# A change to a kernel

A Trainium2 kernel in Tile. Each change is traced through the code before it is run; then its result is given, and at the end why.

## The inputs

From the reference program:

~~~python
D_MODEL = 2048
BATCH = 1
SEQ = 256
DEPTH = 1
NSA_HEADS = 8
NSA_KV_HEADS = 2
NSA_GROUP = NSA_HEADS // NSA_KV_HEADS
HEAD_DIM = 128
NSA_DIM = NSA_HEADS * HEAD_DIM
NSA_KV_DIM = NSA_KV_HEADS * HEAD_DIM
CMP_BLOCK = 32
CMP_STRIDE = 16
SEL_BLOCK = 64
SEL_TOPK = 16
WINDOW = 512
WIN_Q_BLOCK = 128
SEL_Q_BLOCK = 64
ROPE_THETA = 10000.0
FORCE_SCORE = 1e9
DN_HEADS = 8
DN_HEAD_DIM = 128
DN_DIM = DN_HEADS * DN_HEAD_DIM
DN_CHUNK = 64
CONV_K = 4
D_FF = -(-(8 * D_MODEL) // (3 * 256)) * 256
NORM_EPS = 1e-6
NEG_INF = -1e30
IN_SPLITS = (NSA_DIM, 6 * NSA_KV_DIM, 3 * NSA_HEADS, 3 * DN_DIM, DN_DIM, DN_HEADS, DN_HEADS, 2 * D_MODEL)
N_IN = sum(IN_SPLITS)
kernel_name = 'hybrid_nsa_gdn_block'
_drawn_inputs = setup_inputs
def setup_inputs(seed: int = 0) -> dict:
    key = jax.random.key(seed)
    ks = jax.random.split(key, 24)
    def nrm(k, shape, fan_in):
        return jax.random.normal(k, shape, jnp.float32) * fan_in ** -0.5
    def gain(k, shape):
        return 1.0 + 0.02 * jax.random.normal(k, shape, jnp.float32)
    dt = jnp.exp(jax.random.uniform(ks[5], (DEPTH, DN_HEADS), jnp.float32, math.log(1e-3), math.log(1e-1)))
    return {
        'x': jax.random.normal(ks[0], (BATCH, SEQ, D_MODEL), jnp.float32),
        'norm1_w': gain(ks[1], (DEPTH, D_MODEL)),
        'w_in': nrm(ks[2], (DEPTH, D_MODEL, N_IN), D_MODEL),
        'conv_w': nrm(ks[3], (DEPTH, CONV_K, 1, 3 * DN_DIM), CONV_K),
        'a_log': jnp.log(jax.random.uniform(ks[4], (DEPTH, DN_HEADS), jnp.float32, 1.0, 16.0)),
        'dt_bias': dt + jnp.log(-jnp.expm1(-dt)),
        'dn_norm_w': gain(ks[6], (DEPTH, DN_HEAD_DIM)),
        'cmp_pe_k': 0.02 * jax.random.normal(ks[7], (DEPTH, CMP_BLOCK, HEAD_DIM), jnp.float32),
        'cmp_w1_k': nrm(ks[8], (DEPTH, CMP_BLOCK * HEAD_DIM, HEAD_DIM), CMP_BLOCK * HEAD_DIM),
        'cmp_w2_k': nrm(ks[9], (DEPTH, HEAD_DIM, HEAD_DIM), HEAD_DIM),
        'cmp_pe_v': 0.02 * jax.random.normal(ks[10], (DEPTH, CMP_BLOCK, HEAD_DIM), jnp.float32),
        'cmp_w1_v': nrm(ks[11], (DEPTH, CMP_BLOCK * HEAD_DIM, HEAD_DIM), CMP_BLOCK * HEAD_DIM),
        'cmp_w2_v': nrm(ks[12], (DEPTH, HEAD_DIM, HEAD_DIM), HEAD_DIM),
        'w_up_nsa': nrm(ks[13], (DEPTH, NSA_DIM, D_MODEL), NSA_DIM),
        'w_up_dn': nrm(ks[14], (DEPTH, DN_DIM, D_MODEL), DN_DIM),
        'w_o': nrm(ks[15], (DEPTH, D_MODEL, D_MODEL), D_MODEL),
        'norm2_w': gain(ks[16], (DEPTH, D_MODEL)),
        'w_ffn_gate': nrm(ks[17], (DEPTH, D_MODEL, D_FF), D_MODEL),
        'w_ffn_up': nrm(ks[18], (DEPTH, D_MODEL, D_FF), D_MODEL),
        'w_ffn_down': nrm(ks[19], (DEPTH, D_FF, D_MODEL), D_FF),
        'norm_f_w': gain(ks[20], (D_MODEL,)),
    }
def setup_inputs(seed=0):
    import zlib
    import numpy as np
    out = dict(_drawn_inputs(seed))
    spreads = {}
    factors = {'norm1_w': 4.38,
     'dn_norm_w': 8.0,
     'cmp_pe_k': 64.0,
     'cmp_pe_v': 64.0,
     'norm2_w': 13.811,
     'norm_f_w': 8.253}
    for name, (base, spread) in spreads.items():
        noise = np.random.default_rng([zlib.crc32(name.encode()), seed]).standard_normal(out[name].shape)
        drawn = base * np.exp(spread * noise) if base else spread * noise
        out[name] = __import__('jax').numpy.asarray(drawn.astype(out[name].dtype))
    for name, factor in factors.items():
        out[name] = (out[name] * factor).astype(out[name].dtype)
    return out
~~~

## The kernel

This version passes the check below. Parts that the changes do not touch are left out, as marked.

~~~python
import math
from contextlib import ExitStack
import concourse.bass as bass
import concourse.tile as tile
from concourse import mybir
F32 = mybir.dt.float32
F32R = mybir.dt.float32r
I32 = mybir.dt.int32
AF = mybir.ActivationFunctionType
OP = mybir.AluOpType
AX = mybir.AxisListType
P = 128
D = 2048
S = 256
# ... lines 15 to 20 stand in the diff
NEG = -1e30
SCALE = 128 ** -0.5
ZAB_W = [354, 354, 356]
CONSTS = [("ident", 128), ("utri", 128), ("offmask", 128), ("cm", 128), ("sel", 60), ("cmpm", 30),
          ("anyv", 2), ("rc", 256), ("rs", 256)]
SMALLS = [("cw", 96), ("n2", 16), ("pek", 32), ("pev", 32), ("w2k", 128), ("w2v", 128),
          ("dnw", 128), ("alog", 8), ("dtb", 8)]
def offsets(table):
    o, d = 0, {}
    for n, w in table:
        d[n] = (o, w)
        o += w
    return d, o
class Arena:
    def __init__(self):
        self.segs = {}
    def add(self, name, t, n):
        self.segs[name] = (t, [(0, n)])
    def idle(self, name, n):
        return self.segs[name][1] == [(0, n)]
    def drop(self, name, n):
        t, free = self.segs.pop(name)
        assert free == [(0, n)], (name, free)
    def alloc(self, shape, segs="m", p=P):
        n = math.prod(shape)
        n = (n + 7) // 8 * 8
        for s in segs:
            if s not in self.segs:
                continue
            t, free = self.segs[s]
            for i, (o, m) in enumerate(free):
                if m >= n:
                    free[i:i + 1] = [(o + n, m - n)] if m > n else []
                    return Buf(self, s, o, n, t[:p, o:o + math.prod(shape)], shape)
        raise MemoryError(f"arena: {shape} {n}: {[(k, v[1]) for k, v in self.segs.items()]}")
class Buf:
    def __init__(self, arena, seg, o, n, ap, shape):
        self.arena, self.seg, self.o, self.n = arena, seg, o, n
        if len(shape) == 2:
            ap = ap.rearrange("p (a b) -> p a b", b=shape[1])
        elif len(shape) == 3:
            ap = ap.rearrange("p (a b c) -> p a b c", b=shape[1], c=shape[2])
# ... lines 63 to 65 left out
    def free(self):
        f = self.arena.segs[self.seg][1]
        f.append((self.o, self.n))
# ... lines 69 to 75 left out
class Kern:
# ... lines 77 to 80 left out
    def nm(self, s):
        self.uid += 1
        return f"{s}{self.uid}"
    def add(self, gen, lane=0):
        self.lanes[lane].append(gen)
    def pump(self):
        for q in self.lanes:
            while q:
                try:
                    next(q[0])
                    break
                except StopIteration:
                    q.pop(0)
    def drain(self):
        while any(self.lanes):
            self.pump()
    def load(self, src, w, nk=4, parts=None):
        nc = self.nc
        raw = self.wp.tile([P, 2048], F32, tag="raw", bufs=3, name=self.nm("raw"))
        rv = raw[:, :nk * w].rearrange("p (k n) -> p k n", n=w)
        if parts:
            for i, (k0, k1) in enumerate(parts):
                self.on_load(k0, k1)
                (nc.scalar if i < 2 else nc.sync).dma_start(rv[:, k0:k1, :], src[:, k0:k1, :])
        else:
            nc.sync.dma_start(rv, src)
        return rv
    def split_one(self, rv, w, h, ahead):
        nc = self.nc
        hi = self.wp.tile([P, 1024], F32R, tag="hi", bufs=self.NH, name=self.nm("hi"))
        lo = self.wp.tile([P, 1088], F32R, tag="lo", bufs=self.NH, name=self.nm("lo"))
        hv = hi[:, :2 * w].rearrange("p (k n) -> p k n", n=w)
        lv = lo[:, :2 * w].rearrange("p (k n) -> p k n", n=w)
        with self.tc.high_priority(offset=self.HP):
            for k in range(2):
                self.pin(nc.scalar.activation(hv[:, k, :], rv[:, 2 * h + k, :], AF.Copy))
                ahead(2 * h + k)
                self.pin(nc.vector.tensor_tensor(lv[:, k, :], rv[:, 2 * h + k, :], hv[:, k, :].bitcast(F32), op=OP.subtract))
        return hv, lv
    def split(self, rv, w, h, o=0):
        nc = self.nc
        m = rv.shape[1] // 2
        hi = self.wp.tile([P, 1024], F32R, tag="hi", bufs=self.NH, name=self.nm("hi"))
        lo = self.wp.tile([P, 1088], F32R, tag="lo", bufs=self.NH, name=self.nm("lo"))
        hv = hi[:, :m * w].rearrange("p (k n) -> p k n", n=w)
        lv = lo[:, o:o + m * w].rearrange("p (k n) -> p k n", n=w)
        with self.tc.high_priority(offset=self.HP):
            nc.scalar.activation(hv, rv[:, m * h:m * h + m, :], AF.Copy)
            nc.vector.tensor_tensor(lv, rv[:, m * h:m * h + m, :], hv.bitcast(F32), op=OP.subtract)
        return hv, lv
    def group(self, srcs, acts, w=512, t_outer=False):
        if t_outer:
            ps = [self.aux("mm")[:], self.aux("mm")[:]]
        else:
            bank = self.pmain.tile([P, 2, 512], F32, tag="mm", name=self.nm("mm"))
            ps = [bank[:, t, :] for t in range(2)]
        n = len(srcs)
        tail = []
        for c, src in enumerate(srcs):
            rv = self.load(src, w)
            for h in range(2):
                hv, lv = self.split(rv, w, h)
                parts = []
                for k in range(2):
                    i = c * 4 + h * 2 + k
                    parts.append((w, acts(i), hv, lv, k, i == 0, i == 4 * n - 1))
                if t_outer and 2 * c + h >= 2 * n - 3:
                    tail += parts
                else:
                    for part in parts:
                        for t in range(2):
                            self.nat_mm(ps[t], t, *part)
                self.pump()
        for t in range(2):
            for part in tail:
                self.nat_mm(ps[t], t, *part)
        return ps
    def pair(self, srcs, acts, ws, first):
        bank = self.pmain.tile([P, 2, 512], F32, tag="mm", name=self.nm("mm"))
        ps = [[self.aux("mm")[:], self.aux("mm")[:]], [bank[:, t, :] for t in range(2)]]
        n = len(srcs[0])
        for c in range(n):
            for g in range(2):
                w, lead = ws[g], c == 0 and g == 0
                rv = self.load(srcs[g][c], w, parts=[(0, 1), (1, 2), (2, 4)] if lead else None)
                if g == (c == 0) and c + 1 < n:
                    first.load(c + 1)
                for h in range(2):
                    if lead:
                        hv, lv = self.split_one(rv, w, h, first.prep0)
                    else:
                        if g == 0:
                            first.prep(c, h)
                        hv, lv = self.split(rv, w, h)
                    for k in range(2):
                        i = c * 4 + h * 2 + k
                        for t in range(2):
                            self.nat_mm(ps[g][t], t, w, acts(i), hv, lv, k, i == 0, i == 4 * n - 1)
                    self.pump()
        return ps
    def group_t(self, srcs, acts, out=None):
        nc = self.nc
        ps = self.pmain.tile([P, 2, 512], F32, tag="mm", name=self.nm("mm"))[:, :, 0:256]
        n = len(srcs)
        for c, src in enumerate(srcs):
            rv = self.load(src, 256, nk=8)
            for h in range(2):
                hv, lv = self.split(rv, 256, h, 16 * self.nudge)
                self.nudge = False
                for p in range(3):
                    for k in range(4):
                        a = acts(c * 8 + h * 4 + k)
                        for f in range(2):
                            nc.tensor.matmul(ps[:, f], (hv, hv, lv)[p][:, k, f * P:f * P + P], a[:, p % 2, :],
                                             start=c + h + p + k == 0, stop=c == n - 1 and h + p + k == 6,
                                             skip_group_check=True)
                self.pump()
        if out is None:
            return ps
        nc.scalar.activation(out, ps, AF.Copy)
        return out
    def four(self, pool, tag, name, room, o):
        t = pool.tile([P, 4 * 2048 + room], F32R, tag=tag, name=name)
        return [t[:, o + 2048 * i:o + 2048 * (i + 1)].rearrange("p (l k n) -> p l k n", l=2, k=4) for i in range(4)]
    def hilo(self, out, v):
        self.hilo2(out[:, 0], out[:, 1], v)
    def hilo2(self, hi, lo, v):
        self.pin(self.nc.scalar.activation(hi, v, AF.Copy))
        self.nc.vector.tensor_tensor(lo, v, hi.bitcast(F32), op=OP.subtract)
    def nat_mm(self, ps, t, w, a, hv, lv, k, begin, last):
        nc = self.nc
        o = ps[:, :w]
        sl = slice(t * P, (t + 1) * P)
        nc.tensor.matmul(o, a[:, 0, sl], hv[:, k, :], start=begin, stop=False)
        nc.tensor.matmul(o, a[:, 0, sl], lv[:, k, :], start=False, stop=False)
        nc.tensor.matmul(o, a[:, 1, sl], hv[:, k, :], start=False, stop=last)
    def small(self, shape, name, dt=F32, bufs=None):
        kw = {} if bufs is None else dict(tag=name, bufs=bufs)
        tl = self.sp.tile([P] + list(shape), dt, name=self.nm(name), **kw)
        return tl
    def rsqrt(self, v, shape, tag):
        nc = self.nc
        y = self.small(shape, tag + "_y", bufs=2)
        u = self.small(shape, tag + "_u", bufs=2)
        nc.vector.tensor_scalar(y[:].bitcast(I32), v.bitcast(I32), -0.5, float(0x5F3759DF), op0=OP.mult, op1=OP.add)
        for _ in range(3):
# ... lines 227 to 230 left out
    def pin(self, ins):
        return self.tc.keep_in_program_order(ins)
    def aux(self, name="aux"):
        return self.paux.tile([P, 512], F32, tag="aux", bufs=3, name=self.nm(name))
    @staticmethod
    def v4(bank, b=128):
        return bank[:, :].rearrange("p (a b) -> p a b", b=b)
    def bc(self, col, n):
        a = col.shape[1]
        return col.unsqueeze(2).to_broadcast([P, a, n])
    def dn_small(self, ab):
        nc, V = self.nc, self.nc.vector
# ... lines 243 to 245 left out
        T = lambda n: self.small(sh, n)
        x, ax, e, den, s, z, q, r, g = [T("dn" + c) for c in "xaedszqrg"]
        eb = T("eb")
        nc.scalar.activation(eb[:], b, AF.Exp, scale=-1.0)
        V.tensor_scalar(eb[:], eb[:], 1.0, None, op0=OP.add)
        self.beta = T("beta")
        V.reciprocal(self.beta[:], eb[:])
        nega = self.small([8], "nega")
# ... lines 254 to 256 left out
        nc.scalar.activation(e[:], ax[:], AF.Exp, scale=-1.0)
        V.tensor_scalar(den[:], e[:], 2.0, None, op0=OP.add)
        V.reciprocal(den[:], den[:])
# ... lines 260 to 269 left out
        for _ in range(5):
            yield
        bank = self.aux("gcb")
        self.pin(nc.tensor.matmul(bank[:, :16], self.cs["utri"], g[:].rearrange("p a b -> p (a b)"), start=True, stop=True))
# ... lines 274 to 276 left out
        gbank = self.aux("gcT")
        nc.tensor.matmul(gbank[:16, :128], g[:].rearrange("p a b -> p (a b)"), self.cs["utri"], start=True, stop=True)
# ... lines 279 to 286 left out
        self.kd = self.small([8], "kd")
        self.brk = T("brk")
        yield
        for _ in range(3):
# ... lines 291 to 299 left out
        for _ in range(6):
            yield
        order = [(t, hg) for t in range(2) for hg in range(2)]
# ... lines 303 to 321 left out
        V = self.nc.vector
# ... lines 323 to 328 left out
        nc, V = self.nc, self.nc.vector
# ... lines 330 to 342 left out
        nc, V = self.nc, self.nc.vector
# ... lines 344 to 371 left out
        for _ in range(3):
# ... lines 373 to 385 left out
    def solve(self):
        nc, V = self.nc, self.nc.vector
# ... lines 388 to 391 left out
        bank = self.aux("bT")
# ... lines 393 to 396 left out
        for blk in range(4):
# ... lines 398 to 404 left out
        for b in range(4):
            sl = slice(32 * b, 32 * b + 32)
            nc.gpsimd.dma_start(scr[b].rearrange("h j i -> j h i"), self.MT[sl, :, sl])
        nc.gpsimd.dma_start(Lb[:64], scr[:].rearrange("b h j i -> (b h) j i"))
        self.D = ar.alloc([16, 128], "wm")
# ... lines 410 to 430 left out
        for b, sl in enumerate(diag):
            nc.gpsimd.dma_start(self.D[sl, :, sl], scrT[16 * b:16 * b + 16].rearrange("h i c -> i h c"))
        for _ in range(2):
# ... lines 434 to 436 left out
        for b, sl in enumerate(diag):
# ... lines 438 to 441 left out
        for _ in range(6):
            yield
    def prep_v(self, pre, cT, hg):
        nc, V = self.nc, self.nc.vector
        yield from self.conv_taps(pre, cT, 16 + hg * 4)
        for _ in range(2):
# ... lines 448 to 461 left out
        nc, V = self.nc, self.nc.vector
# ... lines 463 to 479 left out
        for _ in range(3):
# ... lines 481 to 490 left out
        for _ in range(2):
            yield
    def dn_main(self):
        nc, V = self.nc, self.nc.vector
# ... lines 495 to 537 left out
        def mm(lhs, rhs, name):
# ... lines 539 to 545 left out
        vn, St, o, tmp = {}, {}, {}, {}
# ... lines 547 to 610 left out
        nc, V = self.nc, self.nc.vector
# ... lines 612 to 626 left out
        nc, V = self.nc, self.nc.vector
        hs = slice(hg * 4, hg * 4 + 4)
        bank = self.aux("oT")
# ... lines 630 to 637 left out
        nc.scalar.activation(oh, bv, AF.Copy, scale=self.dnwc[:])
        V.scalar_tensor_tensor(ol, bv, self.dnwc[:], oh.bitcast(F32), op0=OP.mult, op1=OP.subtract)
        o.free()
    def rope(self, x):
        V = self.nc.vector
        t = self.ar.alloc([2, 256], "my")
        lo, hi = slice(0, 64), slice(64, 128)
        c, s = (self.cs[n].unsqueeze(1).to_broadcast([P, 2, 256]) for n in ("rc", "rs"))
        self.pin(V.tensor_tensor(t[lo], x[hi], s[hi], op=OP.mult))
        self.pin(V.tensor_tensor(t[hi], x[lo], s[lo], op=OP.mult))
        yield
        self.pin(V.tensor_tensor(x.ap, x.ap, c, op=OP.mult))
        self.pin(V.tensor_tensor(x.ap, x.ap, t.ap, op=OP.add))
        t.free()
        yield
    def nsa_kv(self):
        nc, V = self.nc, self.nc.vector
# ... lines 655 to 658 left out
        zt = self.xy.tile([P, ZW], F32R, tag="z", name="zkh")
# ... lines 660 to 685 left out
        for kind in range(2):
            bank = self.paux.tile([P, 512], F32, tag="acc", bufs=1, name=self.nm("hid"))
            for u in range(2):
                rv = self.load(self.t["w1"][kind * 2 + u], 512)
                for h in range(2):
                    hv, lv = self.split(rv, 512, h)
                    for k in range(2):
                        for q in range(2):
                            p = u * 8 + h * 4 + k * 2 + q
                            lhs = KH[:, kind, p:p + 67 * 16 + 1:16]
                            cs = slice(q * 256, q * 256 + 256)
# ... lines 697 to 719 left out
            if kind == 0:
                nc.tensor.matmul(bank[:, :30], self.sm["w2k"], y[:], start=True, stop=True)
                bv = bank[:, :30].rearrange("p (h c) -> p h c", h=2)
                hi, lo = zk[:, 0, :, 256:271], zk[:, 1, :, 256:271]
# ... lines 724 to 736 left out
    def nsa_q(self):
        nc, V = self.nc, self.nc.vector
# ... lines 739 to 792 left out
        def cmp_softmax(t, kvh):
            s = sc[t, kvh]
            sv = s[:, :, 0:15]
# ... lines 796 to 804 left out
            hi = pw[:, :, 0:64].rearrange("p j (a n) -> p j a n", a=2)[:, :, :, 0:15]
# ... lines 806 to 814 left out
        def transp(t, h, s):
            nb = t + 1
            bank = self.aux("pt")
            bv = self.v4(bank)
            for br in range(2):
                for kb in range(nb):
                    nc.tensor.transpose(bv[:, br * nb + kb, :], s[:, br, kb * P:(kb + 1) * P], self.cs["ident"])
            pt = ar.alloc([2 * nb, 128])
            nc.scalar.activation(pt.ap, bv[:, 0:2 * nb, :], AF.Copy)
            s.free()
            return pt
        def values(t, h, pt):
            kvh, nb, j = h // 4, t + 1, h % 4
            if j == 0:
                self.ob = self.paux.tile([P, 512], F32, tag="acc", bufs=1, name=self.nm("oacc"))
# ... lines 830 to 836 left out
        def cmp_values(t, kvh):
            ov = self.v4(self.ob)
            nc.tensor.matmul(self.ob[:], self.vcs[:96, kvh * 128:kvh * 128 + 128], self.pT[kvh][:96], start=False, stop=True, skip_group_check=True)
            if self.onsa is None:
                self.ar.drop("x", 4096)
                self.onsa = self.xy.tile([P, XW[0]], F32R, tag="x", name="onsa")[:, 48:].rearrange("p (l k n) -> p l k n", l=2, k=8)
            oh = self.onsa[:, 0, kvh * 4:kvh * 4 + 4, t * P:(t + 1) * P]
            ol = self.onsa[:, 1, kvh * 4:kvh * 4 + 4, t * P:(t + 1) * P]
            nc.scalar.activation(oh, ov, AF.Copy)
            V.tensor_tensor(ol, ov, oh.bitcast(F32), op=OP.subtract)
        heads = [(t, h) for t in range(2) for h in range(8)]
        ss, pts = {}, {}
        for i in range(len(heads) + 5):
# ... lines 850 to 868 left out
            for _ in range(2):
# ... lines 870 to 872 left out
    def build(self):
        ctx, tc, nc, t = self.ctx, self.tc, self.nc, self.t
        V = nc.vector
        self.NH = 3
        self.nudge = False
        self.HP = 600
        self.wp = ctx.enter_context(tc.tile_pool(name="wp", bufs=3))
        self.cp = ctx.enter_context(tc.tile_pool(name="cp", bufs=1))
        self.sp = ctx.enter_context(tc.tile_pool(name="sp", bufs=1))
        self.hp = ctx.enter_context(tc.tile_pool(name="hp", bufs=1))
        self.xy = ctx.enter_context(tc.tile_pool(name="xy", bufs=1))
        self.dram = ctx.enter_context(tc.tile_pool(name="dram", bufs=1, space=bass.MemoryType.DRAM))
        self.pmain = ctx.enter_context(tc.tile_pool(name="pmain", bufs=2, space=bass.MemoryType.PSUM))
        self.paux = ctx.enter_context(tc.tile_pool(name="paux", bufs=1, space=bass.MemoryType.PSUM))
# ... lines 887 to 890 left out
        self.cs = {n: ct[:, o:o + w] for n, (o, w) in co.items()}
# ... lines 892 to 895 left out
        nc.scalar.activation(warm[:], self.ones[:], AF.Copy)
        n1 = self.cp.tile([P, 16], F32, name="n1t")
        nc.sync.dma_start(n1[:], t["n1"])
        idle = self.aux("idle")
        for _ in range(9):
            self.pin(nc.tensor.matmul(idle[:, :128], self.ones[:, 0:1].to_broadcast([P, P]), self.ones[:, 1:2].to_broadcast([P, P]), start=True, stop=True))
        actx = ExitStack()
        MAIN = 12288
        ap_ = actx.enter_context(tc.tile_pool(name="arena", bufs=1))
        self.ar = Arena()
        main = ap_.tile([P, MAIN], F32, name="main")
        xs = self.xy.tile([P, XW[0]], F32, tag="x", name="xs")
        ys = self.xy.tile([P, XW[1]], F32, tag="y", name="ys")
        self.ar.add("m", main, MAIN)
        self.ar.add("x", xs, 4096)
        self.ar.add("y", ys, 4096)
        zs_ = self.xy.tile([P, ZW], F32, tag="z", name="zsg")
        ws_ = self.xy.tile([P, 4096], F32, tag="w", name="wsg")
        self.ar.add("z", zs_, ZW)
# ... lines 915 to 918 left out
        self.cq = self.small([2, 8], "cq")
# ... lines 920 to 922 left out
        hh = self.four(self.hp, "a", "hh", 16, 0)
        class First:
            def load(_, c):
                if c:
                    nc.sync.dma_start(xT[:, 4 * c:4 * c + 4, :], t["xT"][:, 4 * c:4 * c + 4, :])
            def part(_, k0, k1):
                nc.sync.dma_start(xT[:, k0:k1, :], t["xT"][:, k0:k1, :])
            def prep0(_, k):
                nw, hi, lo = n1[:, k:k + 1], hh[0][:, 0, k, :], hh[0][:, 1, k, :]
                self.pin(V.tensor_scalar(hi, xT[:, k, :], nw, None, op0=OP.mult))
                self.pin(V.scalar_tensor_tensor(lo, xT[:, k, :], nw, hi.bitcast(F32), op0=OP.mult, op1=OP.subtract))
            def prep(_, c, h):
                with tc.high_priority(offset=self.HP):
                    for k in (2 * h, 2 * h + 1):
                        kt = 4 * c + k
                        nw = n1[:, kt:kt + 1]
                        nc.scalar.activation(hh[c][:, 0, k, :], xT[:, kt, :], AF.Copy, scale=nw)
                        V.scalar_tensor_tensor(hh[c][:, 1, k, :], xT[:, kt, :], nw, hh[c][:, 0, k, :].bitcast(F32), op0=OP.mult, op1=OP.subtract)
        first = First()
        self.on_load = first.part
        hact = lambda k: hh[k // 4][:, :, k % 4, :]
        def norm_factor(ss, name):
            v = self.small([2], name + "v")
            V.tensor_scalar(v[:], ss, 1.0 / D, EPS, op0=OP.mult, op1=OP.add)
            r = self.rsqrt(v[:], [2], name)
            return r
        def row_bcast(r, name):
            bank = self.aux(name)
            for tt in range(2):
                self.pin(nc.tensor.matmul(bank[:, tt * P:(tt + 1) * P], r[:, tt:tt + 1].to_broadcast([P, P]), self.cs["ident"], start=True, stop=True))
# ... lines 953 to 956 left out
        ab = self.small([2, 16], "ab")
        self.gat = self.small([2, 24], "gat")
        rstd1 = self.small([2], "rstd1")
        def evac_zab(g, ps):
# ... lines 961 to 963 left out
            for tt in range(2):
                if g == 0:
                    V.tensor_scalar(ab[:, tt, :], ps[tt][:, 0:16], rstd1[:, tt:tt + 1], None, op0=OP.mult)
                    V.tensor_scalar(self.gat[:, tt, :], ps[tt][:, 16:40], rstd1[:, tt:tt + 1], None, op0=OP.mult)
                nc.scalar.activation(self.zs[:, tt, z0:z0 + w - o], ps[tt][:, o:w], AF.Silu, scale=rstd1[:, tt:tt + 1])
        def squares():
            for c in range(4):
                for _ in range(3):
                    yield
                if c == 2:
                    self.pin(nc.sync.dma_start(ct[:], t["consts"]))
                    self.pin(nc.sync.dma_start(st[:], t["smalls"]))
                self.pin(nc.scalar.activation(sq[:, c], xT[:, 4 * c:4 * c + 4, :], AF.Square))
                if c:
                    V.tensor_tensor(sq[:, 0], sq[:, 0], sq[:, c], op=OP.add)
        def rms1(ps):
            s1 = sq[:, 1, 0, :]
            V.tensor_reduce(s1, sq[:, 0].rearrange("p k n -> p n k"), axis=AX.X, op=OP.add)
            bank = self.aux("ssx")
            for tt in range(2):
                self.pin(nc.tensor.matmul(bank[:, tt:tt + 1], s1[:, tt * P:(tt + 1) * P], self.ones[:, 0:1], start=True, stop=True))
# ... lines 985 to 988 left out
            evac_zab(0, ps[0])
            yield
            evac_zab(1, ps[1])
# ... lines 992 to 996 left out
        ps = self.pair(zab[:2], hact, ZAB_W, first)
        self.add(rms1(ps))
        ps = self.group(zab[2], hact, ZAB_W[2])
        evac_zab(2, ps)
# ... lines 1001 to 1012 left out
        for n in ("rc", "rs"):
            V.tensor_tensor(self.cs[n], self.cs[n], self.R[:], op=OP.mult)
# ... lines 1015 to 1020 left out
        ps = self.group([t["nsav"][c] for c in range(4)], hact)
        self.vn = [self.ar.alloc([512]) for _ in range(2)]
        for tt in range(2):
            nc.scalar.activation(self.vn[tt].ap, ps[tt], AF.Copy, scale=rstd1[:, tt:tt + 1])
# ... lines 1025 to 1028 left out
        for g in range(16):
# ... lines 1030 to 1032 left out
            mg.append(m)
        self.drain()
        dact = lambda k: self.odn[:, :, k, :]
        nact = lambda k: self.onsa[:, :, k, :]
        for g in range(8):
            for m in (mg[g], mg[8 + g]):
                self.pin(nc.scalar.activation(m.ap, m.ap, AF.Sigmoid))
# ... lines 1040 to 1042 left out
        xa = self.four(self.hp, "a", "xa", 16, 16)
        xh = lambda g: xa[g // 2][:, :, g % 2 * 2:g % 2 * 2 + 2, :]
        for g in range(8):
# ... lines 1046 to 1049 left out
            if g:
                self.hilo(xh(g - 1), mg[7 + g].ap)
        self.hilo(xh(7), mg[15].ap)
        mact = lambda k: xa[k // 4][:, :, k % 4, :]
        actx.close()
        pb = ctx.enter_context(tc.tile_pool(name="pb", bufs=1, reuse_waits="tile"))
        x1 = []
        x1t = self.xy.tile([P, 2, D], F32, tag="w", name="x1t")
        for tt in range(2):
            xt = x1t[:, tt, :]
            nc.scalar.dma_start(xt, t["x"][:, tt, :])
            x1.append(xt)
        hh = self.four(pb, "h2", "h2", 48, 48)
        ss2 = self.small([2, 4], "ss2")
        for g in range(4):
            ps = self.group([t["wo"][g * 4 + c] for c in range(4)], mact)
            cs = slice(g * 512, g * 512 + 512)
            for tt in range(2):
                V.tensor_tensor(x1[tt][:, cs], ps[tt], x1[tt][:, cs], op=OP.add)
                junk = pb.tile([P, 512], F32, tag="tmp", bufs=4, name=self.nm("junk"))
                nc.scalar.activation(junk[:], x1[tt][:, cs], AF.Square, accum_out=ss2[:, tt, g:g + 1])
                bank = self.aux("x1T")
                bv = self.v4(bank)
                for j in range(4):
                    nc.tensor.transpose(bv[:, j, :], x1[tt][:, g * 512 + j * P:g * 512 + (j + 1) * P], self.cs["ident"])
                xw = pb.tile([P, 4, 128], F32, tag="tmp", bufs=4, name=self.nm("xw"))
                V.tensor_tensor(xw[:], bv, self.bc(self.sm["n2"][:, 4 * g:4 * g + 4], 128), op=OP.mult)
                self.hilo(hh[g][:, :, :, tt * P:(tt + 1) * P], xw[:])
        sst = self.small([2], "sst")
        V.tensor_reduce(sst[:], ss2[:], axis=AX.X, op=OP.add)
        r2 = norm_factor(sst[:], "r2")
        def bcast2():
            for _ in range(3):
                yield
            R2 = row_bcast(r2, "R2")
            self.nudge = True
# ... lines 1086 to 1164 stand in the diff
    ident = np.eye(P, dtype=f)
    utri = (i[:, None] <= i[None, :]).astype(f)
    offmask = (i[:, None] // 32 < i[None, :] // 32).astype(f)
    cm = np.where(i[None, :] <= i[:, None], 0.0, NEG).astype(f)
    sel = np.zeros((P, 2, 2, 15), f)
    for q in range(2):
        for h in range(2):
            for c in range(15):
                for l in range(2):
                    sel[l * 32 + h * 16 + c + q, q, h, c] = 1.0
                    sel[64 + l * 2 + q, q, h, c] = 1.0
    sel = sel.reshape(P, 60)
    tok = i[:, None, None] + P * np.arange(2)[None, :, None]
    end = np.arange(15)[None, None, :] * 16 + 31
    cmpm = np.where(end <= tok, 0.0, NEG).astype(f).reshape(P, 30)
    anyv = (tok[:, :, 0] >= 31).astype(f)
    inv = f(1.0) / (10000.0 ** (np.arange(0, P, 2) / P)).astype(f)
    ang = (np.arange(S, dtype=f)[:, None] * inv[None, :]).astype(f)
    cos, sin = np.cos(ang).astype(f), np.sin(ang).astype(f)
    rc = np.concatenate([cos, cos], axis=1).T
    rs = np.concatenate([sin, -sin], axis=1).T
    d = dict(ident=ident, utri=utri, offmask=offmask, cm=cm, sel=sel, cmpm=cmpm, anyv=anyv, rc=rc, rs=rs)
    return np.ascontiguousarray(np.concatenate([d[n] for n, _ in CONSTS], axis=1))
def pack(inp):
    import numpy as np
    C = np.ascontiguousarray
    def tiles(w, width):
        K, N = w.shape
# ... lines 1193 to 1200 left out
    out["x"] = C(x.reshape(2, P, D).transpose(1, 0, 2))
    zab = np.concatenate([w[:, 6680:6696], w[:, 2560:2584], w[:, 5656:6680]], axis=1)
    c0 = 0
    for i, n in enumerate(ZAB_W):
# ... lines 1205 to 1214 left out
    fg = tiles(g("w_ffn_gate"), 256).reshape(2 * NFG, 1, 2, P, 8, 256)
    fu = tiles(g("w_ffn_up"), 256).reshape(2 * NFG, 1, 2, P, 8, 256)
    out["wfg"] = np.concatenate([fg, fu], axis=1).reshape(NFG * 8, P, 8, 256)
    out["wd"] = tiles(g("w_ffn_down"), 512)
    w1 = [g("cmp_w1_k"), g("cmp_w1_v")]
    out["w1"] = C(np.stack([a.reshape(2, 2, 8, P, P).transpose(1, 3, 2, 0, 4) for a in w1]).reshape(4, P, 4, 512))
    rep = lambda v: np.broadcast_to(v[None, :], (P, v.shape[0]))
# ... lines 1222 to 1227 left out
    out["smalls"] = C(np.concatenate([d[n] for n, _ in SMALLS], axis=1))
    out["consts"] = host_consts(np)
    out["wf"] = C(rep(np.asarray(inp["norm_f_w"])))
    return out
def kernel(**inputs):
# ... lines 1233 to 1237 left out
    for name, a in pack(inputs).items():
        arrays[f"in_{name}"] = a
        aps[name] = nc.dram_tensor(f"in_{name}", a.shape, mybir.dt.from_np(a.dtype), kind="ExternalInput").ap()
    aps["out"] = nc.dram_tensor("out_y", (2, P, D), F32, kind="ExternalOutput").ap()
# ... lines 1242 to 1244 left out
    return r.results[0]["out_y"].reshape(1, S, D)
~~~

## The check

Each version is built for the chip and then run in the instruction-level simulator with its race detector on. The run must end, and the outputs must be finite and agree with the reference within bounds. A version can fail by a data race, a semaphore race, a deadlock, NaN or inf, wrong values, a read of memory that it has not written, or a refusal by the build. The simulator fills memory that was never written with NaN and refuses most reads of bytes that still belong to an earlier tile. Tile gives a tile its slot at its first write; tiles of one tag take their slots in the order in which the code first writes them, while other ready work may be reordered; a deadlock over slots is found when the kernel is built. The race detector takes semaphore waits and drains, with what follows from them, as order. Queue order serves between TensorE's matmuls and transposes, except in the row-tile case below; on another engine it does not order a compute instruction's write after an earlier compute instruction's read, whatever the distance. It also counts as data races, when nothing orders them, two engines on one PSUM bank and 32-partition quadrant, reads included; two matmuls from different row tiles of one tiling mode into one bank and quadrant; and two Pool instructions in which different Q7 cores both read or both write the same 16 partitions, the cores being counted from each operand's start partition. A wait on an engine's compute instruction covers its earlier compute instructions. Most reads of SBUF or PSUM bytes last written under another tensor's name are refused, padding included.

## Change 1, to the kernel above

~~~diff
--- before.py
+++ after.py
@@ -15,6 +15,7 @@
 NKT = D // P
 DFF = 5632
 NFG = DFF // 512
+SEVEN = (12, 13, 14, 15, 16, 17)
 EPS = 1e-6
 ZW = 4288
 XW = (4144, 4112, ZW)
@@ -1086,79 +1087,236 @@
             self.R2b = R2[:, None, :].to_broadcast([P, 2, 256])
         self.add(bcast2())
         h2 = lambda k: hh[k // 4][:, :, k % 4, :]
+        plain = [g for g in range(2 * NFG) if g not in SEVEN]
         fa = []
+        zt = None
         for g in range(2 * NFG):
-            i = g // 2
-            if g % 2 == 0:
-                if i < 4:
-                    if i == 0:
-                        fh = self.four(self.hp, "a", "fa", 16, 16)
-                    f = fh[i]
-                elif i < 10:
-                    if i % 2 == 0:
-                        j = i // 2 - 2
-                        xyt = self.xy.tile([P, XW[j]], F32R, tag="xyz"[j], name=f"fxy{i}")[:, 16 * (j == 1):][:, :4096].rearrange("p (a k n) -> p a k n", a=4, k=4)
-                    f = xyt[:, i % 2 * 2:i % 2 * 2 + 2]
-                else:
-                    f = pb.tile([P, 2064], F32R, name=f"fa{i}")[:, 16:].rearrange("p (l k n) -> p l k n", l=2, k=4)
-                fa.append(f)
             e = self.group_t([t["wfg"][g * 4 + c] for c in range(2)], h2)
             sgt = pb.tile([P, 2, 256], F32, tag="tmp", bufs=4, name=self.nm("sgt"))
             V.tensor_tensor(sgt[:], e, self.R2b, op=OP.mult)
             nc.scalar.activation(sgt[:], sgt[:], AF.Silu)
             nc.gpsimd.tensor_tensor(sgt[:], sgt[:], self.R2b, op=OP.mult)
             e = self.group_t([t["wfg"][g * 4 + 2 + c] for c in range(2)], h2)
+            if g in SEVEN:
+                if zt is None:
+                    zt = self.xy.tile([P, ZW], F32R, tag="z", name="pairs")
+                    fp = [zt[:, o:o + 512].bitcast(F32) for o in (0, 512, 1024, 1536, 3264, 3776)]
+                V.tensor_tensor(fp[SEVEN.index(g)].rearrange("p (k n) -> p k n", k=2), e, sgt[:], op=OP.mult)
+                continue
+            q = plain.index(g)
+            i = q // 2
+            if q % 2 == 0:
+                if i < 4:
+                    if i == 0:
+                        fh = self.four(self.hp, "a", "fa", 16, 16)
+                    f = fh[i]
+                else:
+                    j = i // 2 - 2
+                    if i % 2 == 0:
+                        xyt = self.xy.tile([P, XW[j]], F32R, tag="xyz"[j], name=f"fxy{i}")[:, 16 * (j == 1):][:, :4096].rearrange("p (a k n) -> p a k n", a=4, k=4)
+                    f = xyt[:, i % 2 * 2:i % 2 * 2 + 2]
+                fa.append(f)
             V.tensor_tensor(sgt[:], e, sgt[:], op=OP.mult)
-            self.hilo(fa[i][:, :, g % 2 * 2:g % 2 * 2 + 2, :], sgt[:])
-        fact = lambda k: fa[k // 4][:, :, k % 4, :]
-        w_ = pb.tile([P, 4 * 2048 + 48], F32, tag="h2", name="wf")[:, 0:D]
-        nc.scalar.dma_start(w_, t["wf"])
+            self.hilo(fa[i][:, :, q % 2 * 2:q % 2 * 2 + 2, :], sgt[:])
+        ct_ = pb.tile([P, 8240], F32R, tag="h2", name="comb")
+        v7 = lambda w: w.rearrange("p (m n) -> p m n", n=P)
+        left = []
+        for q in range(6):
+            if q < 4:
+                hi, lo = ct_[:, 1792 * q:1792 * q + 896], ct_[:, 1792 * q + 896:1792 * q + 1792]
+            elif q == 4:
+                hi, lo = zt[:, 0:896], zt[:, 896:1792]
+            else:
+                hi, lo = ct_[:, 7168:8064], zt[:, 1792:2688]
+            left.append((v7(hi), v7(lo)))
+        def sums(blk, lo):
+            a11, a21, a12, a22 = blk
+            V.tensor_tensor(lo(3), a21, a22, op=OP.add)
+            V.tensor_tensor(lo(5), a11, a21, op=OP.subtract)
+            V.tensor_tensor(lo(4), lo(3), a11, op=OP.subtract)
+            V.tensor_tensor(lo(6), a12, lo(4), op=OP.subtract)
+        def parts(hi, lo, v):
+            nc.scalar.activation(hi, v, AF.Copy)
+            V.tensor_tensor(lo, v, hi.bitcast(F32), op=OP.subtract)
+        def lefts():
+            z4 = zt[:, 0:2048].bitcast(F32).rearrange("p (q k t n) -> p q k t n", q=4, k=2, t=2)
+            c4 = ct_[:, 0:7168].rearrange("p (q l m n) -> p q l m n", q=4, l=2, m=7)
+            sums((z4[:, :, 0, 0], z4[:, :, 0, 1], z4[:, :, 1, 0], z4[:, :, 1, 1]), lambda m: c4[:, :, 1, m].bitcast(F32))
+            yield
+            parts(c4[:, :, 0, 0:2], c4[:, :, 1, 0:2], z4[:, :, :, 0])
+            parts(c4[:, :, 0, 2], c4[:, :, 1, 2], z4[:, :, 1, 1])
+            yield
+            for q in range(4):
+                hi, lo = left[q]
+                parts(hi[:, 3:7], lo[:, 3:7], lo[:, 3:7].bitcast(F32))
+                if q % 2:
+                    yield
+            for q in (4, 5):
+                hi, lo = left[q]
+                z1 = fp[q].rearrange("p (k t n) -> p k t n", k=2, t=2)
+                sums((z1[:, 0, 0], z1[:, 0, 1], z1[:, 1, 0], z1[:, 1, 1]), lambda m: lo[:, m].bitcast(F32))
+                yield
+                parts(hi[:, 0:2], lo[:, 0:2], z1[:, :, 0])
+                parts(hi[:, 2], lo[:, 2], z1[:, 1, 1])
+                parts(hi[:, 3:7], lo[:, 3:7], lo[:, 3:7].bitcast(F32))
+                yield
         ssf = self.small([2, 4], "ssf")
         sst = self.small([2], "sstf")
         rf = [None, None]
+        wf = [None] * 4
+        temp = lambda n: pb.tile([P, 512], F32, tag="tmp", bufs=4, name=self.nm(n))[:]
         def scaled(tt, q, eng):
             y = x1[tt][:, q * 512:q * 512 + 512]
             if q == 3:
-                self.pin(V.scalar_tensor_tensor(y, y, rf[tt][:], w_[:, 1536:2048], op0=OP.mult, op1=OP.mult))
+                self.pin(V.scalar_tensor_tensor(y, y, rf[tt][:], wf[3], op0=OP.mult, op1=OP.mult))
             elif eng is nc.scalar:
                 nc.scalar.activation(y, y, AF.Copy, scale=rf[tt][:])
             else:
                 eng.tensor_scalar(y, y, rf[tt][:], None, op0=OP.mult)
             (nc.scalar if eng is nc.scalar or q == 3 - tt else nc.sync).dma_start(t["out"][tt, :, q * 512:q * 512 + 512], y)
-        for g in range(4):
-            if g == 3:
+        b1 = self.pmain.tile([P, 2, 512], F32, tag="mm", name=self.nm("mm"))
+        one = [b1[:, 0, :], b1[:, 1, :], self.aux("mm")[:], self.aux("mm")[:]]
+        b2 = self.pmain.tile([P, 2, 512], F32, tag="mm", name=self.nm("mm"))
+        two = [b2[:, 0, :], b2[:, 1, :], self.aux("mm")[:], self.paux.tile([P, 512], F32, tag="acc", bufs=1, name="mmx")[:]]
+        self.add(lefts())
+        def halved(v):
+            m = v.shape[1]
+            hi = self.wp.tile([P, 1024], F32R, tag="hi", bufs=self.NH, name=self.nm("hi"))
+            lo = self.wp.tile([P, 1088], F32R, tag="lo", bufs=self.NH, name=self.nm("lo"))
+            hv = hi[:, :m * 512].rearrange("p (k n) -> p k n", n=512)
+            lv = lo[:, :m * 512].rearrange("p (k n) -> p k n", n=512)
+            with tc.high_priority(offset=self.HP):
+                nc.scalar.activation(hv, v, AF.Copy)
+                V.tensor_tensor(lv, v, hv.bitcast(F32), op=OP.subtract)
+            return hv, lv
+        for p in range(2):
+            acc, prod = (one, two) if p == 0 else (two, one)
+            begun = set()
+            def mm3(bank, ahi, alo, w, k, last=False):
+                begin = id(bank) not in begun
+                begun.add(id(bank))
+                hv, lv = w
+                nc.tensor.matmul(bank, ahi, hv[:, k, :], start=begin, stop=False)
+                nc.tensor.matmul(bank, ahi, lv[:, k, :], start=False, stop=False)
+                nc.tensor.matmul(bank, alo, hv[:, k, :], start=False, stop=last)
+            def weights(g):
+                raw = self.wp.tile([P, 2048], F32, tag="raw", name=self.nm("raw"))
+                rv = raw[:].rearrange("p (k n) -> p k n", n=512)
+                for c in range(2):
+                    nc.sync.dma_start(rv[:, 2 * c:2 * c + 2, :], t["wd"][(2 * p + c) * NFG + g // 2][:, g % 2 * 2:g % 2 * 2 + 2, :])
+                return rv
+            def four_of(q, c, w, ts=(0, 1), last=False):
+                a = fa[q // 2]
+                for k in range(2):
+                    for tt in ts:
+                        sl = slice(tt * P, tt * P + P)
+                        kk = q % 2 * 2 + k
+                        mm3(acc[2 * tt + c], a[:, 0, kk, sl], a[:, 1, kk, sl], w, k, last and k == 1)
+            def early():
+                p1, p5, p6, p7 = prod
+                ys = [x1[i // 2][:, 1024 * p + i % 2 * 512:][:, :512] for i in range(4)]
+                u, v, w = temp("u"), temp("v"), temp("w")
+                nc.scalar.activation(u, p1, AF.Copy)
+                V.tensor_tensor(ys[0], p1, ys[0], op=OP.add)
+                V.tensor_tensor(u, p6, u, op=OP.add)
+                yield
+                V.tensor_tensor(w, p5, u, op=OP.add)
+                V.tensor_tensor(v, p7, u, op=OP.add)
+                yield
+                V.tensor_tensor(ys[3], p5, ys[3], op=OP.add)
+                V.tensor_tensor(ys[1], w, ys[1], op=OP.add)
+                yield
+                V.tensor_tensor(ys[3], v, ys[3], op=OP.add)
+                V.tensor_tensor(ys[2], v, ys[2], op=OP.add)
+                yield
+            order = [(None, 0), (None, 1), (None, 2)]
+            for q in range(6):
+                order += [(q, 3 + 2 * q), (None, 4 + 2 * q)]
+            order += [(None, 15)]
+            tail = []
+            for n, (s7, q) in enumerate(order):
+                if s7 is not None:
+                    sv = weights(SEVEN[s7])
+                    hi, lo = left[s7]
+                    L = lambda bank, m, w, k, last=False: mm3(bank, hi[:, m, :], lo[:, m, :], w, k, last)
+                    end = s7 == 5
+                    p1, p5, p6, p7 = prod
+                rv = weights(plain[q])
+                if s7 is not None:
+                    w = halved(sv[:, 0:2, :])
+                    L(p1, 0, w, 0, end)
+                    L(acc[0], 1, w, 1)
+                    self.pump()
+                    w = halved(sv[:, 3:4, :])
+                    L(acc[1], 6, w, 0)
+                    d13 = pb.tile([P, 2, 512], F32, name="d13", tag="d13", bufs=1)
+                    d24 = pb.tile([P, 2, 512], F32, name="d24", tag="d24", bufs=1)
+                    with tc.high_priority(offset=self.HP):
+                        V.tensor_tensor(d13[:], sv[:, 2:4, :], sv[:, 0:4:2, :], op=OP.subtract)
+                    self.pin(nc.gpsimd.tensor_tensor(d24[:, 0, :], sv[:, 3, :], d13[:, 0, :], op=OP.subtract))
+                    self.pin(nc.gpsimd.tensor_tensor(d24[:, 1, :], sv[:, 1, :], d24[:, 0, :], op=OP.subtract))
+                for c in range(2):
+                    w = halved(rv[:, 2 * c:2 * c + 2, :])
+                    if p == 1 and n > 12 and (n == 14 or c == 1):
+                        tail.append((q, c, w))
+                    else:
+                        four_of(q, c, w, last=n == len(order) - 1)
+                    if n or c:
+                        self.pump()
+                    if s7 is not None:
+                        w = halved((d13, d24)[c])
+                        if c == 0:
+                            L(p5, 3, w, 0, end)
+                            L(p7, 5, w, 1, end)
+                        else:
+                            L(p6, 4, w, 0, end)
+                            L(acc[2], 2, w, 1)
+                if s7 == 5:
+                    self.add(early())
+                if n == 13:
+                    wf[2 * p] = temp("wf")
+                    wf[2 * p + 1] = temp("wf")
+                    junk = temp("junk")
+                    for c in range(2):
+                        cs = slice(1024 * p + 512 * c, 1024 * p + 512 * c + 512)
+                        nc.scalar.dma_start(wf[2 * p + c], t["wf"][:, cs])
+            for tt in range(2):
+                for q, c, w in tail:
+                    four_of(q, c, w, (tt,), q == 15)
+            self.drain()
+            if p == 1:
                 self.pin(nc.scalar.activation(warm[:], self.ones[:], AF.Sqrt))
-            ps = self.group([t["wd"][g * NFG + c] for c in range(NFG)], fact, t_outer=g == 3)
-            cs = slice(g * 512, g * 512 + 512)
             for tt in range(2):
-                y = x1[tt][:, cs]
-                sv, part = sst[:, tt:tt + 1], ssf[:, tt, g:g + 1]
-                V.tensor_tensor(y, ps[tt], y, op=OP.add)
-                junk = pb.tile([P, 512], F32, tag="tmp", bufs=4, name=self.nm("junk"))
-                nc.scalar.activation(junk[:], y, AF.Square, scale=D ** -0.5, accum_out=part)
-                if g == 3 and tt == 1:
-                    scaled(0, 2, nc.scalar)
-                    scaled(0, 3, V)
-                if g == 3:
-                    root = self.small([1], f"root{tt}")
-                    nc.scalar.activation(root[:], part, AF.Sqrt, bias=sv)
-                V.tensor_scalar(sv, part, sv if g else EPS, None, op0=OP.add)
-                if g < 3:
-                    nc.gpsimd.tensor_tensor(y, y, w_[:, cs], op=OP.mult)
-                    continue
-                rf[tt] = r = self.small([1], f"rf{tt}")
-                V.reciprocal(r[:], root[:])
-                V.tensor_tensor(root[:], r[:], r[:], op=OP.mult)
-                V.scalar_tensor_tensor(root[:], root[:], -0.5, sv, op0=OP.mult, op1=OP.mult)
-                V.scalar_tensor_tensor(r[:], root[:], 1.5, r[:], op0=OP.add, op1=OP.mult)
-                if tt == 0:
-                    scaled(0, 0, nc.scalar)
-                    scaled(0, 1, nc.gpsimd)
-                else:
-                    scaled(1, 0, V)
-                    scaled(1, 1, nc.scalar)
-                    scaled(1, 2, V)
-                    scaled(1, 3, V)
+                for c in range(2):
+                    g = 2 * p + c
+                    cs = slice(g * 512, g * 512 + 512)
+                    y = x1[tt][:, cs]
+                    sv, part = sst[:, tt:tt + 1], ssf[:, tt, g:g + 1]
+                    V.tensor_tensor(y, acc[2 * tt + c], y, op=OP.add)
+                    nc.scalar.activation(junk, y, AF.Square, scale=D ** -0.5, accum_out=part)
+                    if g == 3 and tt == 1:
+                        scaled(0, 2, nc.scalar)
+                        scaled(0, 3, V)
+                    if g == 3:
+                        root = self.small([1], f"root{tt}")
+                        nc.scalar.activation(root[:], part, AF.Sqrt, bias=sv)
+                    V.tensor_scalar(sv, part, sv if g else EPS, None, op0=OP.add)
+                    if g < 3:
+                        nc.gpsimd.tensor_tensor(y, y, wf[g], op=OP.mult)
+                        continue
+                    rf[tt] = r = self.small([1], f"rf{tt}")
+                    V.reciprocal(r[:], root[:])
+                    V.tensor_tensor(root[:], r[:], r[:], op=OP.mult)
+                    V.scalar_tensor_tensor(root[:], root[:], -0.5, sv, op0=OP.mult, op1=OP.mult)
+                    V.scalar_tensor_tensor(r[:], root[:], 1.5, r[:], op0=OP.add, op1=OP.mult)
+                    if tt == 0:
+                        scaled(0, 0, nc.scalar)
+                        scaled(0, 1, nc.gpsimd)
+                    else:
+                        scaled(1, 0, V)
+                        scaled(1, 1, nc.scalar)
+                        scaled(1, 2, V)
+                        scaled(1, 3, V)
 def host_consts(np):
     f = np.float32
     i = np.arange(P)
~~~

### Trace

1. Hunks in order.
 - `SEVEN` names six gate/up groups, 12 to 17.
 - The FFN loop keeps those products in a `z` tile `pairs` as plain fp32. The other groups go to `fa` in tags `a`, `x` and `y`.
 - The `h2` slot gets `comb` instead of `wf`. `lefts`, `sums` and `parts` build left operands in `comb` and `pairs`.
 - All eight PSUM banks are taken as `one` and `two`. The down projection becomes two passes with `mm3`, `halved`, `d13`, `d24`, a `tail` and `early()`.
 - `wf` becomes four `tmp` tiles, and the final norm moves into each pass.

2. Group indices. `2 * NFG` is 22 and `plain` is 0..11 and 18..21, 16 entries. For q=0..7, i=0..3 in `fh`. At q=8 (g=8), i=4, j=0, tag `x`; q=10 uses its second half. At q=12 (g=18), i=6, j=1, tag `y`; q=14 (g=20) is the last. `zt` is made at g=12. The slices start at 0, 512, 1024, 1536, 3264 and 3776; the last ends at 4288 = `ZW`. Nothing runs out of bounds.

3. Space. The removed `fa10` took 2064*4 = 8256 bytes per partition. `d13` and `d24` take 4096 each, 8192 together. `comb` is 8240 words, equal to `hh` (4*2048+48). The total does not grow.

4. Do the left operands overwrite products still needed? `z4` covers words 0..2048 of `zt`. Groups q<4 write only `comb`: 4*1792 = 7168 words. For q=4, hi is `zt[0:896]` and lo is `zt[896:1792]`; for q=5, hi is `comb[7168:8064]` and lo is `zt[1792:2688]`. All reads of `z4` stand in the first two steps of `lefts`, before q=4. `fp[4]` and `fp[5]` begin at 3264, outside every written range. The order comes from Tile's tracking of overlapping bytes, so the products survive.

5. Are they traced before their use? `pump` runs once at n=0 and twice each at n=1 and n=2, five steps. The steps are: sums, parts 0:3, splits q0/q1, splits q2/q3, sums q4. Group s7=0 at n=3 reads `left[0]`, finished by step 3. Three pumps at n=3 and one more at n=4 finish all of `lefts`, before s7=4 at n=11. `lo[:, 3:7]` holds fp32 sums, then is copied to hi and replaced in place by the F32R remainder. All of m=0..6 is written.

6. Algebra. In `z4` the index pair is (k, token half), so the four blocks are a11, a21, a12, a22 as named. The sums are S1=a21+a22 (m3), S2=S1-a11 (m4), S3=a11-a21 (m5) and S4=a12-S2 (m6). In `sv`, slots 0..3 are B11, B21, B12, B22. `d13` is [B12-B11, B22-B12] = [T1, T3]. `d24[0]` is B22-T1 = T2, and `d24[1]` is B21-T2. The products are P1=a11*B11, P5=S1*T1, P7=S3*T3 and P6=S2*T2. `acc[0]` gets a12*B21, `acc[1]` gets S4*B22, and `acc[2]` gets a22*(B21-T2), the needed sign. `early` gives C11 P1, C12 P1+P6+P5, C21 P1+P6+P7 and C22 P1+P6+P7+P5. These are the Winograd sums, and `ys[0..3]` match `acc[2*tt+c]`.

7. PSUM banks. `b1` and `b2` use four banks, three `aux` and one `acc` bring the total to eight. Each list holds stable AP objects, so `id(bank)` starts each once per pass. Each matmul covers all 128 partitions and 512 columns, so start clears only its own group. Pass 1 starts `two` after the reads in `early()` of pass 0, and starts `one` after the pass 0 epilogue. Both are tracked dependencies on the same tiles, and `drain()` has already put `early` in the trace.

8. Do the `hi`/`lo` slots suffice with NH=3? In pass 1 the tail takes (13,1), (14,0), (14,1) and (15,1); (15,0) is direct. After (14,1) all three slots may be held, and (15,0) needs one. In strict PE order the tail matmuls of (13,1) come later, which would be a cycle. However (13,1) writes `acc[1]` and `acc[3]`, while (15,0) writes `acc[0]` and `acc[2]`. No `pin` stands on them. The tail matmuls of (13,1) are ready as soon as their weights exist and may be scheduled first, freeing a slot. Then (15,0) runs and frees it for (15,1). No data cycle exists; the build must use its freedom to reorder.

9. `tmp` slots, four. First writes in code order are `wf`, `wf`, u, w, v; `junk` is written only in the epilogue. v needs a fifth slot and reads u, so w must go. w is last read by `V.tensor_tensor(ys[1], w, ys[1], op=OP.add)`, traced after v. That add does not depend on v: its bytes are another 512 columns than `ys[3]`. It is ready and unpinned, so the same reordering answers it.

10. Stop flags. In pass 1, (15,0) sets stop on `acc[0]` and `acc[2]`, and then (14,0) from `tail` accumulates with start False and stop False. The Trainium skill's PSUM page says `last_mm` behaves as a plain accumulate, so the value is correct on the chip. The existence of `skip_group_check` shows a builder or simulator check whose reach the printed lines do not state, and `mm3` does not pass it. This stays a risk, not a finding.

11. Operands. The Pool instructions of the new passes read and write SBUF only, among it `sv`, `d13`, `d24`, `x1` and `wf`. The second Pool subtraction reads `d24[:, 0]` on the same partitions each core wrote. `halved((d13, d24)[c])` passes a tile without `[:]`; whether the builder takes that is not shown. The two weight DMAs fill all four k slots of `raw`, whose pool default of 3 equals the earlier `bufs=3`.

12. Final norm. g=0 seeds with EPS for each tt, and g=1..3 add on. `wf[g]` is loaded before use; `wf[3]` is read in `scaled`. Pass 0 scales only columns below 1024, and pass 1 adds only above, so no scaled column receives a later product.

13. Weighing: the algebra, byte ranges and bank lifetimes close. The riskiest new access is the write of the (15,0) weight halves with three slots held; it closes through the independent banks of (13,1), since `four_of` targets `acc[2 * tt + c]`. Deadlock over these slots, then a refusal over group flags, are the residual dangers. A pass is forecast.

Verdict before the run: it passes the check (chance of passing: 66 in 100).

### Result

The version deadlocked.

~~~text
DeadlockException: Deadlock detected!
Tile hi1705_15155 (needed by I-15157, InstActivation from kernel.py::1189) is waiting for a slot of tag 'hi' of pool 'wp' (bufs=3); all of that tag's slots are held by hi1689_15114, hi1697_15136, hi1702_15146.
If the tiles on a line above must be live at the same time, raise bufs= for their tag or give some of them another tag.
  line 1400, in kernel: with tile.TileContext(nc) as tc, ExitStack() as ctx:
~~~

## Trying a fix

`hi1705` is the weight half (15,0) of pass 1, written at line 1189, in `halved`. By the `nm` count, the holders `hi1689`, `hi1697` and `hi1702` are the halves (13,1), (14,0) and (14,1). All three stand in `tail`, whose matmuls are traced only after the loop. `NH` is 3, so (15,0) finds no slot. The line at fault is `if p == 1 and n > 12 and (n == 14 or c == 1):`. Step 8 saw this cycle and counted on reordering, which the build did not supply. The repair must leave at most three deferred halves, with no direct half behind them: (14,1), (15,0) and (15,1). That also puts the last product of every bank on its stop flag. `early` has the same slip: `v` may need the slot of `w` before the last use of `w` is traced.

~~~diff
--- before.py
+++ after.py
@@ -1222,8 +1222,8 @@
                 yield
                 V.tensor_tensor(w, p5, u, op=OP.add)
+                V.tensor_tensor(ys[1], w, ys[1], op=OP.add)
                 V.tensor_tensor(v, p7, u, op=OP.add)
                 yield
                 V.tensor_tensor(ys[3], p5, ys[3], op=OP.add)
-                V.tensor_tensor(ys[1], w, ys[1], op=OP.add)
                 yield
                 V.tensor_tensor(ys[3], v, ys[3], op=OP.add)
@@ -1258,5 +1258,5 @@
                 for c in range(2):
                     w = halved(rv[:, 2 * c:2 * c + 2, :])
-                    if p == 1 and n > 12 and (n == 14 or c == 1):
+                    if p == 1 and n + c > 14:
                         tail.append((q, c, w))
                     else:
~~~

In code order every earlier half is consumed before the last three take the three `hi` and `lo` slots, and no later half asks for one. The four `tmp` slots serve `wf`, `wf`, `u` and `w`, then `v` after `w`. Space and arithmetic are unchanged, and no product follows a stop flag in its bank. What remains is a race or a value fault that the deadlock hid, which makes a pass likely but not certain. Chance of passing: 83 in 100.

The patched version was refused by the build.

~~~text
DOES NOT COMPILE: [INTERNAL_ERROR] [NCC_INLA001] Unhandled exception with message: === BIR verification failed ===
Reason: Instruction output is consumed by FP32r matmult I-13616 but is not rounded to FP32r
Instruction: I-13516
Opcode: TensorTensor
Instruction Source: (TensorTensor: I-13516)Source Kernel "kernel:"File "kernel.py",line 1134
Output index: 0
Argument AP:
Access Pattern: [[8240,128],[1792,4],[1,128]]
Offset: 1280
Memory Location: {comb_13472}@SB<0,178304>(128x32960)#Internal DebugInfo: <comb_13472||[128, 8240]>
[cut]
~~~

### A second try, on top of the first

The slot deadlock is gone; the build now shows a fault that it hid. Tensor `comb`, step 1792, count 4 and offset 1280 = 896 + 3*128 name the write of `lo(3)` for the first four operands in `sums`, through `.bitcast(F32)`. `parts` later replaces those sums in place, one operand at a time, but the verifier still ties the unrounded write to FP32r matmul I-13616. The printed message is cut. The same slip stands in `pairs`: plain products fill words 0 to 2047, and operands 4 and 5 then put FP32r data there. Storing rounded sums would lose their remainder. The repair therefore needs plain values in tensors that no such matmul reads: `tmp` tiles for the sums and last two products, an F32 `pairs`, and a second `z` tile for the operands.

~~~diff
--- before.py
+++ after.py
@@ -1100,6 +1100,6 @@
             if g in SEVEN:
                 if zt is None:
-                    zt = self.xy.tile([P, ZW], F32R, tag="z", name="pairs")
-                    fp = [zt[:, o:o + 512].bitcast(F32) for o in (0, 512, 1024, 1536, 3264, 3776)]
+                    zt = self.xy.tile([P, ZW], F32, tag="z", name="pairs")
+                    fp = [zt[:, o:o + 512] for o in (0, 512, 1024, 1536, 3264, 3776)]
                 V.tensor_tensor(fp[SEVEN.index(g)].rearrange("p (k n) -> p k n", k=2), e, sgt[:], op=OP.mult)
                 continue
@@ -1120,4 +1120,5 @@
             self.hilo(fa[i][:, :, q % 2 * 2:q % 2 * 2 + 2, :], sgt[:])
         ct_ = pb.tile([P, 8240], F32R, tag="h2", name="comb")
+        rest = self.xy.tile([P, ZW], F32R, tag="z", name="rest")
         v7 = lambda w: w.rearrange("p (m n) -> p m n", n=P)
         left = []
@@ -1126,7 +1127,7 @@
                 hi, lo = ct_[:, 1792 * q:1792 * q + 896], ct_[:, 1792 * q + 896:1792 * q + 1792]
             elif q == 4:
-                hi, lo = zt[:, 0:896], zt[:, 896:1792]
+                hi, lo = rest[:, 0:896], rest[:, 896:1792]
             else:
-                hi, lo = ct_[:, 7168:8064], zt[:, 1792:2688]
+                hi, lo = ct_[:, 7168:8064], rest[:, 1792:2688]
             left.append((v7(hi), v7(lo)))
         def sums(blk, lo):
@@ -1140,25 +1141,25 @@
             V.tensor_tensor(lo, v, hi.bitcast(F32), op=OP.subtract)
         def lefts():
-            z4 = zt[:, 0:2048].bitcast(F32).rearrange("p (q k t n) -> p q k t n", q=4, k=2, t=2)
+            z4 = zt[:, 0:2048].rearrange("p (q k t n) -> p q k t n", q=4, k=2, t=2)
             c4 = ct_[:, 0:7168].rearrange("p (q l m n) -> p q l m n", q=4, l=2, m=7)
-            sums((z4[:, :, 0, 0], z4[:, :, 0, 1], z4[:, :, 1, 0], z4[:, :, 1, 1]), lambda m: c4[:, :, 1, m].bitcast(F32))
-            yield
             parts(c4[:, :, 0, 0:2], c4[:, :, 1, 0:2], z4[:, :, :, 0])
             parts(c4[:, :, 0, 2], c4[:, :, 1, 2], z4[:, :, 1, 1])
-            yield
-            for q in range(4):
+            keep = []
+            for q in (4, 5):
+                kept = temp("keep")
+                nc.scalar.activation(kept, fp[q], AF.Copy)
+                keep.append(kept)
+            yield
+            for q in range(6):
                 hi, lo = left[q]
-                parts(hi[:, 3:7], lo[:, 3:7], lo[:, 3:7].bitcast(F32))
-                if q % 2:
+                z1 = (fp[q] if q < 4 else keep[q - 4]).rearrange("p (k t n) -> p k t n", k=2, t=2)
+                sv = v7(temp("sum"))
+                sums((z1[:, 0, 0], z1[:, 0, 1], z1[:, 1, 0], z1[:, 1, 1]), lambda m: sv[:, m - 3])
+                if q > 3:
+                    parts(hi[:, 0:2], lo[:, 0:2], z1[:, :, 0])
+                    parts(hi[:, 2], lo[:, 2], z1[:, 1, 1])
+                parts(hi[:, 3:7], lo[:, 3:7], sv)
+                if q % 2 or q > 3:
                     yield
-            for q in (4, 5):
-                hi, lo = left[q]
-                z1 = fp[q].rearrange("p (k t n) -> p k t n", k=2, t=2)
-                sums((z1[:, 0, 0], z1[:, 0, 1], z1[:, 1, 0], z1[:, 1, 1]), lambda m: lo[:, m].bitcast(F32))
-                yield
-                parts(hi[:, 0:2], lo[:, 0:2], z1[:, :, 0])
-                parts(hi[:, 2], lo[:, 2], z1[:, 1, 1])
-                parts(hi[:, 3:7], lo[:, 3:7], lo[:, 3:7].bitcast(F32))
-                yield
         ssf = self.small([2, 4], "ssf")
         sst = self.small([2], "sstf")
~~~

Every tensor that the FP32r matmuls read now gets rounded writes only. The two kept products and a running sum need at most four `tmp` slots, and `rest` starts after the last read of `pairs`, so no slot waits in a circle. No tag grows. The five pumps before n=3 complete all six operands. The main risk is a further verifier rule or a numerical or race fault that the refusal hid. Chance of passing: 77 in 100.

The patched version passed the check.

The run confirms that the patched version builds and passes; it was not run on a chip. The first edit cures the slot cycle. No run tested the early `ys[1]` add or the plain `pairs` tile alone, so the need for either is unproven. Given up are part of the deferral, the in-place sums and their batching over four operands; two copies are added, and `rest` waits for the last reads of `pairs`. No further place to mend shows.

## Why change 1 failed

Slots: code order keeps a deferral safe only if no tile of the same tag that is first written before the deferred matmuls needs the slot, whether that tile is itself consumed directly or deferred. The passing kernel kept this rule in `group`: `2 * c + h >= 2 * n - 3` defers a suffix of three halves, as many as `NH`. For (14,0) the wait is forced, because its tail matmuls follow those of (15,0) in `acc[0]` and `acc[2]`. (13,1) has no such tie in the printed data; its slot was not freed either, likely because the TensorE work kept the code's order.

The refusal that followed has its own rule: the build wants an output that an FP32r matmul is taken to consume to be rounded when it is written. A later rounded write in pieces did not satisfy it for the batched sums. In the code's order the bytes are rounded before the matmul reads them, so the second patch mends no wrong value there: it gives the build a form that it accepts.

On a chip. The build stops while the instructions are being ordered, so no program exists and nothing reaches a chip.

The trace in hindsight. Step 8 found the exact place and dismissed it: freedom to reorder was taken as a guarantee that the build would use it, and a missing `pin` proves nothing of the kind. The step also did not note that (14,0) truly waits behind (15,0) on the same banks. Step 13 repeated the error by calling the case closed through independent banks.

Step 9 closed the `tmp` tiles by the same argument. The message does not name that tag. Pass 0 had the same order in `early`, and the first build got past it: the later halves of pass 1 write the bank that is `p7` in pass 0, so `v` had its slot there. The old order is thus a risk, not a shown fault as the try's "same slip" suggests. The patched version moved the add of `w` before `v`.

Step 10's risk, a stop on (15,0) before (14,0) accumulates, was not settled. The patched version lacks it, since (14,0) is direct and stands before (15,0), whose stop comes last on those banks.

Step 5 described the fp32 sums and the remainder that replaces them in place. It checked that all of m=0..6 is written, but not whether the build accepts plain writes into a tile that feeds FP32r matmuls.

To carry over. When matmuls are deferred while their operand tiles stay live, count the held tiles against `bufs` at each later first write of that tag, in code order. Treat a cycle that only an optional reordering would break as a likely deadlock. Keep plain fp32 intermediates out of tiles that FP32r matmuls read, unless the build is known to accept the rounded write that replaces them.
